# A change to a kernel

A Trainium2 kernel in Tile. Each change is traced through the code before it is run; then its result is given, and at the end why.

## The inputs

From the reference program:

~~~python
D_MODEL = 1024
BATCH = 1
SEQ = 128
DEPTH = 1
DEC_BATCH = 1
DEC_SEQ = 512
PAST_LEN = 256
GRID_W = 64
POS_BASE = 10000.0
EPS = 1e-6
HG_HEADS = 4
HG_DK = 128
HG_DV = 128
HG_WIDTH = HG_HEADS * HG_DV
HG_CHUNK = 16
SG_GROUPS = 4
SG_WIDTH = 512
SG_GROUP_DIM = SG_WIDTH // SG_GROUPS
SG_CHUNK = 128
POOL_WINDOWS = (2, 4, 8, 16)
POOL_WIDTH = 512
POOL_GROUP_DIM = POOL_WIDTH // len(POOL_WINDOWS)
N_BRANCH = 3
IN_COLS = 5 * HG_WIDTH + 2 * SG_WIDTH + POOL_WIDTH + N_BRANCH * D_MODEL
D_FF = 2816
CONV_WIDTH = 3
N_MOD = 6
kernel_name = "hybrid_hgrn2_sgmlp_pool_diffusion_step"
_drawn_inputs = setup_inputs
def setup_inputs(seed: int = 0) -> dict:
    key = jax.random.key(seed)
    ks = jax.random.split(key, 32)
    f32 = jnp.float32
    nrm = lambda k, shape, s: jax.random.normal(k, shape, f32) * s
    D = D_MODEL
    return {
        'x_prompt': nrm(ks[0], (BATCH, SEQ, D), 1.0),
        'x_sample': nrm(ks[1], (DEC_BATCH, DEC_SEQ, D), 1.0),
        'c': nrm(ks[2], (DEC_BATCH, D), 1.0),
        'state_hgrn': nrm(ks[3], (DEC_BATCH, DEPTH, 2, HG_HEADS, HG_DK, HG_DV), 0.5),
        'c_ctx': nrm(ks[4], (D,), 1.0),
        'norm_mix': 1.0 + nrm(ks[5], (DEPTH, D), 0.05),
        'norm_ffn': 1.0 + nrm(ks[6], (DEPTH, D), 0.05),
        'w_ada': nrm(ks[7], (DEPTH, D, N_MOD * D), 0.5 * D ** -0.5),
        'b_ada': nrm(ks[8], (DEPTH, N_MOD * D), 0.02),
        'w_in': nrm(ks[9], (DEPTH, D, IN_COLS), D ** -0.5),
        'lb_logits': nrm(ks[10], (DEPTH, 2, HG_WIDTH), 0.5),
        'hg_norm': 1.0 + nrm(ks[11], (DEPTH, HG_DV), 0.05),
        'w_branch_hg': nrm(ks[12], (DEPTH, HG_WIDTH, D), HG_WIDTH ** -0.5),
        'w_branch_sg': nrm(ks[13], (DEPTH, SG_WIDTH, D), SG_WIDTH ** -0.5),
        'w_branch_pool': nrm(ks[14], (DEPTH, POOL_WIDTH, D), POOL_WIDTH ** -0.5),
        'w_out': nrm(ks[15], (DEPTH, D, D), D ** -0.5),
        'sg_norm': 1.0 + nrm(ks[16], (DEPTH, SG_WIDTH), 0.05),
        'sg_w': nrm(ks[17], (DEPTH, SG_GROUPS, SG_CHUNK, SG_CHUNK), SG_CHUNK ** -0.5),
        'sg_b': 1.0 + nrm(ks[18], (DEPTH, SG_GROUPS, SG_CHUNK), 0.1),
        'pool_w': nrm(ks[19], (DEPTH, len(POOL_WINDOWS), POOL_GROUP_DIM, POOL_GROUP_DIM), POOL_GROUP_DIM ** -0.5),
        'pool_scale': 1.0 + nrm(ks[20], (DEPTH, POOL_WIDTH), 0.1),
        'ffn_up': nrm(ks[21], (DEPTH, D, 2 * D_FF), D ** -0.5),
        'ffn_conv_w': nrm(ks[22], (DEPTH, CONV_WIDTH, 2 * D_FF), CONV_WIDTH ** -0.5),
        'ffn_conv_b': nrm(ks[23], (DEPTH, 2 * D_FF), 0.02),
        'ffn_down': nrm(ks[24], (DEPTH, D_FF, D), D_FF ** -0.5),
        'final_norm': 1.0 + nrm(ks[25], (D,), 0.05),
    }
def setup_inputs(seed=0):
    import zlib
    import numpy as np
    out = dict(_drawn_inputs(seed))
    spreads = {}
    factors = {'state_hgrn': 25.202,
     'norm_ffn': 4.078,
     'hg_norm': 8.0,
     'sg_norm': 8.0,
     'sg_b': 5.271,
     'pool_scale': 4.014,
     'ffn_conv_b': 8.0}
    for name, (base, spread) in spreads.items():
        noise = np.random.default_rng([zlib.crc32(name.encode()), seed]).standard_normal(out[name].shape)
        drawn = base * np.exp(spread * noise) if base else spread * noise
        out[name] = __import__('jax').numpy.asarray(drawn.astype(out[name].dtype))
    for name, factor in factors.items():
        out[name] = (out[name] * factor).astype(out[name].dtype)
    return out
~~~

## The kernel

This version passes the check below. Parts that the changes do not touch are left out, as marked.

~~~python
from contextlib import ExitStack
import numpy as np
import concourse.bass as bass
import concourse.tile as tile
from concourse import mybir
from concourse._compat import with_exitstack
F32 = mybir.dt.float32
F32R = mybir.dt.float32r
I32 = mybir.dt.int32
AF = mybir.ActivationFunctionType
ALU = mybir.AluOpType
PSUM = bass.MemoryType.PSUM
P = 128
D = 1024
KD = D // P
TS, TP = 512, 128
T = TS + TP
NT = T // P
HALF = T // 2
GAP = 4
TF = T + GAP
H = TF // 2
DFF = 2816
NFF = DFF // P
HK = KD // 2
WBUFS = 9
NH = 4
# ... lines 28 to 31 left out
OFF_Q, OFF_FF, OFF_FB, OFF_ZI, OFF_ZG, OFF_ZU, OFF_ZV, OFF_ZP, OFF_GATE = (
# ... lines 33 to 48 left out
def block_kernel(ctx: ExitStack, tc, x_prompt, x_sample, state, w_ada, w_in, w_bhg, w_bsg,
                 w_bpool, w_out, ffn_up, ffn_down, final_norm, sg_b, params, sg_wT, pool_w,
                 ident_c, masks_c, coltab, rowtab, edge_c, gate_b,
# ... lines 52 to 54 left out
    def pool(stack, name, bufs=1, space=None, side="left"):
# ... lines 56 to 65 left out
    dram = ctx.enter_context(tc.tile_pool(name="dram", bufs=1, space=bass.MemoryType.DRAM))
# ... lines 67 to 69 left out
    ZA, ZB, ZW = 8, 8 + TS + 16, 8 + TS + 16 + TP + 8
# ... lines 71 to 75 left out
    psA = pool(psst, "psA", space=PSUM)
    psB = pool(psst, "psB", space=PSUM)
    xnT = mpool.tile([P, KD, T], F32, tag="m", name="xnT")
    xts = [spool.tile([P, D], F32, name=f"xt{i}") for i in range(NT)]
# ... lines 80 to 91 left out
    def rsqrt_mean(out, ss, n, eps=EPS):
        nc.gpsimd.tensor_scalar(out, ss, 1.0 / n, eps, op0=ALU.mult, op1=ALU.add)
        nc.gpsimd.tensor_tensor(out, out, negh[:, :ss.shape[-1]], op=ALU.pow)
    def split(hi, lo, src):
        nc.scalar.activation(hi, src, AF.Copy)
        nc.vector.tensor_tensor(lo, src, hi.bitcast(F32), op=ALU.subtract)
    def wraw(parts, nk, pl=None, bufs=4):
        raw = (pl or wpool).tile([P, 1024], F32, tag="raw", name="raw", bufs=bufs)
        n = sum(src.shape[-1] for _, src in parts)
# ... lines 101 to 104 left out
    def wpair(raw):
        nk, n = raw.shape[1:]
        return tuple(wpool.tile([P, 1024], F32R, tag="w", name=name, bufs=WBUFS)[:, 0:nk * n]
                     .rearrange("p (a b) -> p a b", a=nk) for name in ("wh", "wl"))
    def wsplit(raw):
        ws = wpair(raw)
        split(*ws, raw)
        return ws
# ... lines 113 to 116 left out
    def rows_unit(w, n, q):
        return (w, ((n * 512, 512),), 2 * q, 2)
    def unit_parts(u):
        w, spans, k0, nk = u
        at, parts = 0, []
        for c0, n in spans:
            parts.append((at, w[k0 * P:(k0 + nk) * P, c0:c0 + n].rearrange("(k p) c -> p k c", p=P)))
# ... lines 124 to 127 left out
    plan = ([rows_unit(w_in, OFF_ZI // 512, q) for q in range(4)]
            + [cols_unit(w_in, c + h * P) for h in range(NH) for c in (OFF_Q, OFF_FF, OFF_FB, OFF_ZG)]
            + [cols_unit(w_in, OFF_GATE + j * P) if what == "g" else cols_unit(w_bhg, j * P, NH)
               for what, j in HG_ORDER]
            + [rows_unit(w_out, n, q) for n in range(2) for q in range(4)]
            + [rows_unit(ffn_down, n, q) for n in range(2) for q in range(NFF // 2)])
    planned, fetched = iter(plan), []
    def fetch(n):
        while len(fetched) < n:
            u = next(planned, None)
            if u is None:
                return
            fetched.append((u, wsplit(wraw(unit_parts(u), u[3]))))
    def unit(u, ahead=2):
        fetch(1)
        got, ws = fetched.pop(0)
        assert got[1:] == u[1:] and got[0] is u[0]
        fetch(ahead)
        return ws
    def mm3(out, ws, xs, first, last, more=False):
        (wh, wl), (xh, xl) = ws, xs
        nc.tensor.matmul(out, lhsT=wh, rhs=xh, start=first, stop=False, skip_group_check=more)
        nc.tensor.matmul(out, lhsT=wh, rhs=xl, start=False, stop=False, skip_group_check=more)
        nc.tensor.matmul(out, lhsT=wl, rhs=xh, start=False, stop=last, skip_group_check=more)
    now, due = [0], []
    def later(n, fn):
        at = now[0] + n
        i = sum(d <= at for d, _ in due)
        due.insert(i, (at, fn))
# ... lines 157 to 163 left out
    def features(ps, ws, xs, spans, nk=KD):
        for i, (a, b) in spans:
            for k in range(nk):
                mm3(ps[:, i, 0:b - a], ws(k) if callable(ws) else tuple(w[:, k, :] for w in ws),
                    tuple(x[:, k, a:b] for x in xs), k == 0, k == nk - 1)
                if k % 2 == 1:
                    tick()
    def tokens(w, n, xs, tile_, done, ahead=True):
        ws = [unit(rows_unit(w, n, q), 0) for q in range(4)]
        for i in range(NT):
            ps = tile_()
            for k in range(KD):
                mm3(ps, tuple(t[:, k, i * P:(i + 1) * P] for t in xs), tuple(w[:, k % 2, :] for w in ws[k // 2]),
                    k == 0, k == KD - 1)
                if k == KD - 1:
                    done(i, ps)
                if k % 2 == 1:
                    if i == NT - 1 and ahead:
                        fetch(min(k // 2 + 1, 3))
                    tick()
    def load_x(i):
        nc.sync.dma_start(xts[i][:], x_sample[0, i * P:(i + 1) * P, :] if i < 4 else x_prompt[0])
    def load_zv(q):
        wzv[q] = wraw(unit_parts(rows_unit(w_in, OFF_ZV // 512, q)), 2)
    def load_mod(k):
        spans = ((k * P, P), (D + k * P, P))
        for k0 in (0, 4):
            araw.append(wraw(unit_parts((w_ada, spans, k0, 4)), 4, spool, RAWS))
# ... lines 192 to 208 left out
    def ada(raw, k0, ps, mixed=True):
# ... lines 210 to 224 left out
    def set_shift(sh, base, j, t):
        n = t.shape[1]
        nc.vector.tensor_tensor(sh[:, j:j + n, :], t, wide(par("b_ada", base * KD + j, n)), op=ALU.add)
    def set_scale(sc, base, gain, j, t):
        n = t.shape[1]
        jj = base * KD + j
        nc.vector.tensor_tensor(sc[:, j:j + n, :], t, wide(b1[:, jj:jj + n]), op=ALU.add)
        nc.vector.tensor_tensor(sc[:, j:j + n, :], sc[:, j:j + n, :], wide(par(gain, j, n)), op=ALU.mult)
    gscr = dram.tile([2, 2, D], F32, name="gscr")
    def load_gate(pl, n):
        g = pl.tile([P, 2, D], F32, tag="gbc", name="gbc", bufs=1)
        a = gscr[:]
        nc.sync.dma_start(g[:], bass.AP(a.tensor, a.offset + n * 2 * D, [[0, P], [D, 2], [1, D]]))
        return g
    xscr = dram.tile([TS, D], F32, name="xscr")
    ZS = ((0, (0, HALF)), (1, (HALF, T)))
    hx = (hpool.tile([P, KD, T], F32R, name="h1h"), hpool.tile([P, KD, T], F32R, name="h1l"))
    qscr = dram.tile([P, 2, HK, HALF], F32, name="qscr")
    vscr = dram.tile([P, NT, 512], F32, name="vscr")
    junk = spool.tile([P, D], F32, name="junk")
    def modulate1(k, between=lambda: None):
        full = xnT[:, k, :]
        if k == 0:
            nc.vector.tensor_scalar(full[:, 0:TS], xnT[:, k, 0:TS], sc1[:, k, 0:1], sh1[:, k, 0:1],
                                    op0=ALU.mult, op1=ALU.add)
        for v, a, b in ((0, 0, TS), (1, TS, T))[k == 0:]:
            nc.scalar.activation(full[:, a:b], xnT[:, k, a:b], AF.Identity,
                                 bias=sh1[:, k, v:v + 1], scale=sc1[:, k, v:v + 1])
        nc.scalar.activation(hx[0][:, k, :], full, AF.Copy)
        between()
        nc.vector.tensor_tensor(hx[1][:, k, :], full, hx[0][:, k, :].bitcast(F32), op=ALU.subtract)
    rs, xns, pts = {}, {}, {}
    def positions(i):
        nc.vector.tensor_tensor(xts[i][:, 0:512], xts[i][:, 0:512], pps[i][:], op=ALU.add)
        nc.vector.tensor_tensor(xts[i][:, 512:], xts[i][:, 512:], ctab[:], op=ALU.add)
    def factor(i):
# ... lines 261 to 263 left out
        rsqrt_mean(rs[i][:], ss[:], D)
    def scaled(i):
        xns[i] = spool.tile([P, D], F32, tag="xn", name="xn", bufs=3)
        nc.vector.tensor_scalar(xns[i][:], xts[i][:], rs[i][:], None, op0=ALU.mult)
    def transpose1(i):
        pts[i] = [psA.tile([P, 4, P], F32, tag="zv", name="pt", bufs=6) for hf in range(2)]
# ... lines 270 to 275 left out
    def conditioning():
# ... lines 277 to 280 left out
        nc.vector.tensor_scalar(b1[:], par("b_ada", 0, 48), 1.0, None, op0=ALU.add)
# ... lines 282 to 294 left out
    with tc.manual_schedule(engines={mybir.EngineType.Activation, mybir.EngineType.DVE, mybir.EngineType.Pool}):
        nc.scalar.activation(rowsr[:], rows_[:], AF.Copy)
        pps = [psA.tile([P, 512], F32, tag="zv", name="pp", bufs=6) for i in range(4)]
# ... lines 298 to 318 left out
        next(mods)
# ... lines 320 to 323 left out
        next(mods)
        transpose1(4)
        wh, wl = wpair(wzv[0])
        ws = wh, wl
        nc.scalar.activation(wh, wzv[0], AF.Copy)
        transposed1(4, (0,))
        def between():
            transposed1(4, (1,))
            nc.vector.tensor_tensor(wl, wzv[0], wh.bitcast(F32), op=ALU.subtract)
        modulate1(0, between)
        next(mods)
        next(mods)
    zv_ps = {i: psA.tile([P, 512], F32, tag="zv", name=f"zv{i}", bufs=6) for i in range(5)}
    for k in range(KD):
        if k % 2 == 0 and k:
            ws = wsplit(wzv[k // 2])
        if k + 3 < KD:
            load_mod(k + 3)
        if k % 2 == 0 and k + 2 < KD:
            load_zv(k // 2 + 1)
        if k == KD - 2:
            for i in range(4):
                nc.sync.dma_start(xscr[i * P:(i + 1) * P, :], xts[i][:])
            fetch(2)
        for i in range(NT):
            tok = slice(i * P, (i + 1) * P)
            if k:
                mm3(zv_ps[i][:], tuple(x[:, k, tok] for x in hx), tuple(w[:, k % 2, :] for w in ws), False, k == KD - 1)
            elif i == 0:
                for x, w in ((0, 0), (0, 1), (1, 0)):
                    for r in range(NT):
                        nc.tensor.matmul(zv_ps[r][:], lhsT=hx[x][:, k, r * P:(r + 1) * P], rhs=ws[w][:, k % 2, :],
                                         start=(x + w == 0), stop=False)
            if i == 1:
                next(mods, None)
                next(mods, None)
    lb = keep.tile([P, 8], F32, name="lb")
    lb1 = keep.tile([P, 8], F32, name="lb1")
    tc.keep_in_program_order(nc.vector.tensor_tensor(lbe[:], par("lb", 0, 8), par("lb", 0, 8), op=ALU.subtract))
    nc.gpsimd.memset(lbr[:], float(np.e))
    nc.gpsimd.tensor_tensor(lbe[:], lbr[:], lbe[:], op=ALU.pow)
    nc.vector.reciprocal(lbr[:], lbe[:])
    nc.vector.tensor_tensor(lbe[:], lbe[:], lbr[:], op=ALU.mult)
    nc.vector.tensor_tensor(lb[:], lbe[:], lbe[:], op=ALU.subtract)
    nc.vector.tensor_scalar(lb1[:], lb[:], -1.0, 1.0, op0=ALU.mult, op1=ALU.add)
    for i in range(NT):
        nc.scalar.activation(vsg[:, i, :], zv_ps[i][:], AF.Gelu_apprx_tanh)
        ss = small.tile([P, 1], F32, name="ss")
        nc.scalar.activation(junk[:, :512], vsg[:, i, :], AF.Square, accum_out=ss[:])
        rs = small.tile([P, 1], F32, name="rs")
        rsqrt_mean(rs[:], ss[:], 512)
        nc.vector.tensor_scalar(vsg[:, i, :], vsg[:, i, :], rs[:], None, op0=ALU.mult)
# ... lines 376 to 385 stand in the diff
    ps_q = pool(zps, "ps_q", bufs=5, space=PSUM)
    def px_tile(name="px"):
        return ps_px.tile([P, 2, 512], F32, tag="px", name=name)
    def q_tile():
        return ps_q.tile([P, 512], F32, tag="q", name="q")[:, 0:HALF]
    def halves(ap):
        return ap.rearrange("p (h c) -> p h c", h=2)
    x11, x12, x21, x22 = (xnT[:, a:a + HK, c:c + HALF] for a in (0, HK) for c in (0, HALF))
    zq1, zq2, zt3 = (tuple(zk.tile([P, HK, HALF], F32R, name=name + part) for part in "hl")
                     for name in ("zq1", "zq2", "zt3"))
    zq4 = tuple(x[:, 0:HK, HALF:] for x in hx)
    for n in range(2):
        nc.sync.dma_start(qscr[:, n], zq4[n].bitcast(F32))
    nc.vector.tensor_tensor(x11, x11, x12, op=ALU.subtract)
    split(zq1[0][:], zq1[1][:], x11)
    nc.vector.tensor_tensor(x12, x22, x12, op=ALU.subtract)
    nc.vector.scalar_tensor_tensor(x22, x11, -1.0, x22, op0=ALU.mult, op1=ALU.subtract)
    split(zq2[0][:], zq2[1][:], x22)
    split(zt3[0][:], zt3[1][:], x12)
    nc.vector.scalar_tensor_tensor(x21, x21, -1.0, x22, op0=ALU.mult, op1=ALU.subtract)
    split(*zq4, x21)
    z11, z21, z22 = (tuple(x[:, a:a + HK, c:c + HALF] for x in hx) for a, c in ((0, 0), (HK, 0), (HK, HALF)))
    merged = mpool.tile([P, KD, T], F32, tag="m", name="merged")
    sgw = zk.tile([P, NH, P], F32, tag="sgw", name="sgw", bufs=1)
    nc.sync.dma_start(sgw[:], sg_wT)
    sgb = zk.tile([P, NH, P], F32, name="sgb")
    nc.sync.dma_start(sgb[:], sg_b)
    edge = zk.tile([P, 4, 2, 8], F32, name="edge")
    nc.sync.dma_start(edge[:], edge_c)
    gb = zk.tile([P, 2, 256], F32, name="gb")
    nc.sync.dma_start(gb[:], gate_b)
    def branch_operand(pl, name):
        return (pl.tile([P, NH, T], F32R, tag="oh", name=name + "h", bufs=1),
# ... lines 419 to 425 stand in the diff
            yield None
        raws = [wraw(unit_parts(cols_unit(w_in, c)), KD) for c in (c0, c0 + P)]
        a11, a12, a21, a22 = (half_of(r, n) for r in raws for n in range(2))
        sm = zk.tile([P, HK * P], F32, tag="s", name="s", bufs=1)[:].rearrange("p (k c) -> p k c", k=HK)
        nc.vector.tensor_tensor(sm, a21, a22, op=ALU.add)
        nc.vector.tensor_tensor(a21, a21, a11, op=ALU.add)
        f = {}
        def put(ws, *names):
            for n, name in enumerate(names):
                f[name] = tuple(half_of(w, n) for w in ws)
        put(wsplit(raws[0]), "A11", "A12")
        nc.vector.tensor_tensor(a11, a11, sm, op=ALU.add)
        nc.vector.tensor_tensor(a12, a12, a11, op=ALU.add)
        ws = wpool.tile([P, 1024], F32R, tag="w", name="ws", bufs=WBUFS)[:].rearrange("p (k c) -> p k c", k=KD)
        f["s"] = half_of(ws, 0), half_of(ws, 1)
        split(*f["s"], sm)
        put(wsplit(raws[0]), "t", "u")
        yield f
        put(wsplit(raws[1]), "w", "A22")
        yield f
    pending = []
    def z_pair(done, extra=()):
        f = made.pop()
        extra = list(extra) + [lambda: None] * 2
        def product(bank, what, xs, first=False):
            for k in range(HK):
                mm3(bank, tuple(w[:, k, :] for w in f[what]), tuple(x[:, k, :] for x in xs),
                    first and k == 0, k == HK - 1, not first)
                if k % 2 == 1:
                    tick()
        a, b = q_tile(), q_tile()
        product(a, "A11", z11, True)
# ... lines 458 to 483 stand in the diff
            done(1, g1, a)
        pending.append(rest)
    def activated(func):
        def done(n, g, a=None):
            if n == 0:
                nc.scalar.activation(g[:], g[:], func)
            else:
                nc.scalar.activation(g[:, HALF:], g[:, HALF:], func, scale=-1.0)
                nc.scalar.activation(g[:, 0:HALF], a, func, scale=-1.0)
        return done
    def spatial(g, u):
# ... lines 495 to 501 stand in the diff
        nc.vector.tensor_tensor(mixf, mixf, u[:], op=ALU.mult)
        split(osg[0][:, g, :], osg[1][:, g, :], mixf)
    forms = pair_forms()
    made = [next(forms)]
    next(forms)
    gelu = activated(AF.Gelu_apprx_tanh)
    for g0 in (0, 2):
        def gelu_done(n, u, a=None, g0=g0):
            gelu(n, u, a)
            later(6, lambda: spatial(g0 + n, u))
# ... lines 512 to 519 stand in the diff
    scratch_ = []
    def pooling(g, z):
        w = WINDOWS[g]
        if not scratch_:
            a = wide_scratch("pooling")
            scratch_.extend(a[:, n * ZW:(n + 1) * ZW] for n in range(4))
        zp, *ws = scratch_[g % 2], scratch_[2], scratch_[3]
        for a, b in ((0, ZA), (ZA + TS, ZB), (ZB + TP, ZW)):
            nc.vector.memset(zp[:, a:b], 0.0)
        for sign, src, a, b in z:
            nc.scalar.activation(zp[:, a + ZA:b + ZA] if b <= TS else zp[:, a + ZB - TS:b + ZB - TS], src, AF.Copy,
                                 scale=sign)
        s = zp
        lo, hi = 0, ZW
        m = 1
        while m < w:
            s2 = ws[m.bit_length() % 2]
            a, b = (1, 0) if m == 1 else (m // 2, m // 2)
            lo, hi = lo + a, hi - b
            nc.vector.tensor_tensor(s2[:, lo:hi], s[:, lo - a:hi - a], s[:, lo + b:hi + b], op=ALU.add)
            s = s2
            m *= 2
        e = w // 2
        for r, c0 in ((0, ZA), (1, ZA + TS - e)):
            step = ZB - ZA if r == 0 else ZB + TP - ZA - TS
# ... lines 545 to 555 stand in the diff
        while ada_plan and len(ada_raws) < n:
            m, k = ada_plan.pop(0)
            ada_raws.append(wraw(unit_parts((w_ada, ((m * D, D),), k, 1)), 1, zk, 2))
    def ada_gate(n, ps):
        g = zk.tile([P, HK * P], F32, tag="s", name="g", bufs=1)[:, 0:256]
        nc.vector.tensor_tensor(g, ps, gb[:, n, :], op=ALU.add)
        for q in range(4):
            nc.sync.dma_start(gscr[n, :, q * 256:(q + 1) * 256], g[32 * q:32 * q + 2, :])
    def ada_rest():
        for m in (2, 5, 3, 4):
            ps = ps_px.tile([P, 256], F32, tag="ada", name="ada")[:]
            for k in range(KD):
                fetch_ada(1)
                ada(ada_raws.pop(0), k, ps, m in (3, 4))
                fetch_ada(2)
                if k == KD - 1:
                    if m in (2, 5):
                        ada_gate(m // 3, ps)
                    elif m == 3:
                        set_shift(sh2, 3, 0, per_feature(ps, KD))
                    else:
                        set_scale(sc2, 4, "norm_ffn", 0, per_feature(ps, KD))
                if k % 2 == 1:
                    yield
    rest = ada_rest()
    def products(j, w_b, o, gates, first):
        raw = wraw(unit_parts((w_b, ((j * P, 2 * P),), 0, NH)), NH)
# ... lines 583 to 589 stand in the diff
            nc.vector.tensor_tensor(halves(m if first else g[:]), ps[:, :, 0:HALF], halves(g[:]), op=ALU.mult)
            if not first:
                nc.vector.tensor_tensor(m, m, g[:], op=ALU.add)
        return [lambda n=n: columns(n) for n in range(2)]
    sigmoid = activated(AF.Sigmoid)
    def gate_pair(extra):
        gates = []
        def done(n, g, a=None):
            gates.append(g)
# ... lines 599 to 620 stand in the diff
        pending.pop(0)()
    for n in range(2):
        nc.sync.dma_start(zq4[n].bitcast(F32), qscr[:, n])
    for f in extra:
        f()
    drain()
    zps.close()
    zst.close()
    ogst = ExitStack()
    og = pool(ogst, "og")
    oh = (og.tile([P, NH, T], F32R, name="ohgh"), og.tile([P, NH, T], F32R, name="ohgl"))
    hzst = ExitStack()
    hz = pool(hzst, "hz", side="right")
    hst = ExitStack()
    hp = pool(hst, "hp", side="right")
# ... lines 636 to 642 stand in the diff
    def mm_tile(name="mm"):
        return ps_mm.tile([P, 2, 512], F32, tag="mm", name=name)
    def aux_tile(name="aux"):
        return ps_aux.tile([P, 8, P], F32, tag="aux", name=name)
    def z_cols(c0):
        ws = unit(cols_unit(w_in, c0))
        ps = mm_tile()
        features(ps, ws, hx, ZS)
        return ps
    def flat(t):
        return t[:].rearrange("p a b -> p (a b)")
    def head_inputs(h):
        q = hz.tile([P, T], F32, tag="q", name="q", bufs=1)
        tot = hz.tile([P, 2, T], F32, tag="tot", name="tot", bufs=2)
        xk = hz.tile([P, 2, T], F32, tag="xk", name="xk", bufs=2)
        gz = hz.tile([P, T], F32, tag="gz", name="gz", bufs=2)
        def sig():
            return hz.tile([P, T], F32, tag="sig", name="sig", bufs=2)
        def forget(ps, d):
            at = slice(d * NH + h, d * NH + h + 1)
            for to, sign, bias in ((tot[:, 1 - d, :], 1.0, lb[:, at]), (xk[:, d, :], -1.0, 0.0)):
                sg = sig()
                nc.scalar.activation(halves(sg[:]), ps[:, :, 0:HALF], AF.Sigmoid, scale=sign)
                nc.scalar.activation(to, sg[:], AF.Identity, scale=lb1[:, at], bias=bias)
        def silu(ps, dst, scale):
            sg = sig()
            nc.scalar.activation(halves(sg[:]), ps[:, :, 0:HALF], AF.Sigmoid)
# ... lines 670 to 675 stand in the diff
        return q, tot, xk, gz
    def head(h, q, tot, xk, gz):
        hv = slice(h * P, (h + 1) * P)
        sf = [hp.tile([P, P], F32, tag=f"sf{c}", name=f"sf{c}") for c in range(4)]
        sb = [hp.tile([P, P], F32, tag=f"sb{c}", name=f"sb{c}") for c in range(4)]
        nc.sync.dma_start(sf[0][:], state[0, 0, 0, h])
        nc.sync.dma_start(sb[3][:], state[0, 0, 1, h])
        xq = hp.tile([P, 2, T], F32, tag="xq", name="xq")
        nc.vector.tensor_tensor(xq[:], tot[:], q[:].rearrange("p (a t) -> p a t", a=1).to_broadcast([P, 2, T]),
                                op=ALU.mult)
        kd = hp.tile([P, T], F32, tag="kd", name="kd", bufs=2)
        nc.vector.tensor_tensor(kd[:], xk[:, 0, :], xk[:, 1, :], op=ALU.add)
        def scores(ck, rhs):
            px = aux_tile("scores")
            for i in range(NT):
                nc.tensor.matmul(px[:, i, :], lhsT=ck[:, i * P:(i + 1) * P], rhs=rhs(i), start=True, stop=True)
            return px
        at = hp.tile([P, NT, P], F32, tag="at", name="at")
        yield 3
        px = scores(kd, lambda i: q[:, i * P:(i + 1) * P])
        nc.vector.tensor_tensor(at[:], px[:, 0:NT, :],
                                ident[:].rearrange("p (a t) -> p a t", a=1).to_broadcast([P, NT, P]), op=ALU.mult)
        x = T
        for n, m in enumerate(LEVELS):
            ck = hp.tile([P, T], F32, tag="kd", name="ck", bufs=2)
            nc.scalar.activation(ck[:].rearrange("p (b s m) -> p b s m", s=2, m=m), level_view(xk, 0, T, m), AF.Copy)
            kv = level_view(xk, 0, T, m)
            nc.vector.tensor_tensor(kv, kv, sibling_view(tot, x + 1, -(x + 1), x, T, m), op=ALU.mult)
            yield LEVEL_TICKS[n]
            px = scores(ck, lambda i: level_view(xq, i * P, P, m))
            qv = level_view(xq, 0, T, m)
            nc.vector.tensor_tensor(qv, qv, sibling_view(tot, 1, x - 1, x, T, m), op=ALU.mult)
            nc.vector.copy_predicated(at[:], masks[:, n:n + 1, :].to_broadcast([P, NT, P]), px[:, 0:NT, :])
            x //= 2
            t2 = hp.tile([P, T >> (n % 2)], F32, tag=f"tot{n % 2}", name="tot2")
            a = tot[:]
            ev, od = (bass.AP(a.tensor, a.offset + o, [list(a.ap[0]), [2, 2 * x]]) for o in (0, 1))
            nc.vector.tensor_tensor(t2[:, 0:2 * x], ev, od, op=ALU.mult)
            tot = t2
        yield 2
        kts = []
        for d, chunks in enumerate(((0, 1, 2, 4), (1, 2, 3, 4))):
            px = aux_tile("kt")
            for n, c in enumerate(chunks):
                nc.tensor.transpose(px[:, n, :], xk[:, d, c * P:(c + 1) * P], ident[:])
            k = hp.tile([P, 4, P], F32, tag="kt", name="kt", bufs=2)
            nc.scalar.activation(k[:], px[:, 0:4, :], AF.Copy)
            kts.append((chunks, k))
        yield 2
        for d, (chunks, k) in enumerate(kts):
# ... lines 726 to 728 left out
            if d == 0:
                for c in range(3):
                    nc.vector.scalar_tensor_tensor(sf[c + 1][:], sf[c][:], tot[:, NT + c:NT + c + 1], pu[:, c, :],
                                                   op0=ALU.mult, op1=ALU.add)
            else:
                for c in (3, 2, 1):
                    nc.vector.scalar_tensor_tensor(sb[c - 1][:], sb[c][:], tot[:, c:c + 1], pu[:, c - 1, :],
                                                   op0=ALU.mult, op1=ALU.add)
            ns = hp.tile([P, P], F32, tag="ns", name="ns", bufs=2)
            nc.scalar.activation(ns[:], pu[:, 3, :], AF.Copy)
# ... lines 739 to 766 left out
    def all_heads():
        for h in range(NH):
# ... lines 769 to 772 left out
    def step():
        n = next(steps, None)
        if n is not None:
            later(n, step)
    step()
    for h in range(NH):
        ready.append(head_inputs(h))
    gates = []
    for tag in ("tot", "xk"):
        g = hz.tile([P, 2, T], F32, tag=tag, name="hgate2", bufs=2)
        gates += [g[:, 0, :], g[:, 1, :]]
    gates += [hz.tile([P, T], F32, tag=tag, name="hgate", bufs=b)[:]
              for tag, b in (("gz", 2), ("sig", 2), ("sig", 2), ("q", 1))]
    mst = ExitStack()
    for n, (what, j) in enumerate(HG_ORDER):
# ... lines 788 to 792 left out
        if what == "g":
            ps = z_cols(OFF_GATE + j * P)
            nc.scalar.activation(halves(gates[j]), ps[:, :, 0:HALF], AF.Sigmoid)
        else:
            ps, g = mm_tile(), gates[j]
            features(ps, unit(cols_unit(w_bhg, j * P, NH)), oh, ZS, NH)
            nc.vector.tensor_tensor(halves(g), ps[:, :, 0:HALF], halves(g), op=ALU.mult)
            nc.vector.tensor_tensor(merged[:, j, :], merged[:, j, :], g, op=ALU.add)
# ... lines 801 to 812 left out
    x2 = mpool.tile([P, NT, D], F32, tag="m", name="x2")
    nc.sync.dma_start(x2[:, 0:4, :], xscr[:].rearrange("(i p) d -> p i d", p=P))
    nc.sync.dma_start(x2[:, 4, :], x_prompt[0])
    x2scr = dram.tile([P, NT, D], F32, name="x2scr")
    def quarter(pl, name):
        return tuple(pl.tile([P, HK, H], F32R, tag="bf", name=name + part, bufs=6) for part in "hl")
    b11, b21, b22 = (quarter(bp, name) for name in ("b11", "b21", "b22"))
    b12 = tuple(b12p.tile([P, HK, H], F32R, name="b12" + part) for part in "hl")
    h2 = hfp.tile([P, KD, TF], F32, tag="hf", name="h2")
    nc.vector.memset(h2[:, :, TS:TS + GAP], 0.0)
    for t in b12 + b22:
        nc.vector.memset(t[:, :, TS - H:TS - H + GAP].bitcast(F32), 0.0)
    nconv = keep.tile([P, 3 * NFF], F32, name="nconv")
    nc.vector.tensor_scalar(nconv[:], par("conv_w", 3 * NFF, 3 * NFF), -1.0, None, op0=ALU.mult)
    def residual(i, n, ps, t):
        sl = slice(n * 512, (n + 1) * 512)
        nc.vector.tensor_tensor(t, ps, gate[:, i // 4, sl], op=ALU.mult)
        nc.vector.tensor_tensor(x2[:, i, sl], x2[:, i, sl], t, op=ALU.add)
# ... lines 831 to 833 left out
    def squares(i, n, sq, r):
# ... lines 835 to 837 left out
        if n == 0:
            nc.gpsimd.tensor_scalar(fh, ss[:], 1.0 / D, EPS, op0=ALU.mult, op1=ALU.add)
            return None
        rs = small.tile([P, 1], F32, name="rs")
        rsqrt_mean(rs[:], ss[:], D, fh)
        return rs
    def project(i, n, ps):
        residual(i, n, ps, hz.tile([P, T], F32, tag="gz", name="rt", bufs=2)[:, 0:512])
        xn = hz.tile([P, 2, T], F32, tag="tot", name="xn2", bufs=2)[:].rearrange("p a b -> p (a b)")[:, 0:D]
# ... lines 847 to 852 left out
        next(steps, None)
        rs = squares(i, n, xn[:, 0:512], 0)
        next(steps, None)
# ... lines 856 to 858 left out
        next(steps, None)
# ... lines 860 to 868 left out
    def transposed(i):
# ... lines 870 to 875 left out
        for c, op in ((sc2, ALU.mult), (sh2, ALU.add)):
# ... lines 877 to 890 left out
        for (hi, lo), c, src in parts:
            nc.scalar.activation(hi[:, :, c], src, AF.Copy)
# ... lines 893 to 903 left out
    def sums(p):
        s = hz.tile([P, T], F32, tag="q", name="s", bufs=1)[:, 0:512].rearrange("p (k c) -> p k c", k=HK)
        a21, a22 = (half_of(raws[p, 1], n) for n in range(2))
        nc.vector.tensor_tensor(s, a21, a22, op=ALU.add)
        nc.vector.tensor_tensor(a21, a21, half_of(raws[p, 0], 0), op=ALU.add)
        forms[p, "sum"] = s
    def sums2(p):
        a11, a12 = (half_of(raws[p, 0], n) for n in range(2))
        nc.vector.tensor_tensor(a11, a11, forms[p, "sum"], op=ALU.add)
        nc.vector.tensor_tensor(a12, a12, a11, op=ALU.add)
    def high(p, what, src, room=None):
# ... lines 915 to 919 left out
        nc.scalar.activation(hi, src, AF.Copy)
# ... lines 921 to 924 left out
    def one_form():
        return (wpool.tile([P, 1024], F32R, tag="w", name="ws", bufs=WBUFS)[:].rearrange("p (k c) -> p k c", k=KD),)
# ... lines 927 to 929 left out
    def first_unit(p):
        raws[p, 0] = up_raw(p, 0)
        if p == 0:
            room = tuple(hz.tile([P, 2, T], F32, tag="xk", name="w2", bufs=2)[:].rearrange("p a b -> p (a b)")
                         [:, 0:D].bitcast(F32R).rearrange("p (k c) -> p k c", k=KD) for _ in range(2))
            high(p, "A1", raws[p, 0], room)
            low(p, "A1")
        else:
            hi = one_form()[0]
            nc.scalar.activation(hi, raws[p, 0], AF.Copy)
            los = [hz.tile([P, T], F32, tag="sig", name="w2", bufs=2)[:, 0:512].bitcast(F32R)
                   .rearrange("p (k c) -> p k c", k=HK) for _ in range(2)]
# ... lines 942 to 944 left out
    def product(p, what, bank, xs, first=False):
        if what[0:2] == "A1":
            hi, lo = forms[p, "A1"][0:2]
            n = int(what[2])
            ws = (half_of(hi, n), lo[n] if isinstance(lo, list) else half_of(lo, n))
        elif what == "s":
            ws = of(p, "s")
        else:
            ws = of(p, *{"t": ("tu", 0), "u": ("tu", 1), "w": ("wA", 0), "A22": ("wA", 1)}[what])
        for k in range(HK):
            mm3(bank[:, 0:H], tuple(w[:, k, :] for w in ws), tuple(x[:, k, :] for x in xs),
                first and k == 0, k == HK - 1, not first)
    def early(p, n):
        if n == 0:
            banks[p, "a"] = up_tile()
            product(p, "A10", banks[p, "a"], b11, True)
        else:
            banks[p, "b"] = up_tile()
            product(p, "A11", banks[p, "b"], b21, True)
    def evacuate(p, n, bank):
        nc.scalar.activation(evs[p][:, n, :], bank[:, 0:H], AF.Copy)
    def add_to(u, bank, ev):
        nc.vector.tensor_tensor(u, bank[:, 0:H], ev, op=ALU.add)
# ... lines 968 to 974 left out
    def conv_rest(p, s):
        w0, w2 = (conv_weight(p, s, r) for r in (0, 2))
        acc, u = accs[p, s], us[p][:, s, :]
        for w, o, x in ((w0, acc[:, 1:TF], u[:, 0:TF - 1]), (w2, acc[:, 0:TF - 1], u[:, 1:TF])):
            nc.vector.scalar_tensor_tensor(o, x, w, o, op0=ALU.mult, op1=ALU.add)
    def clear_gap(p, s):
        nc.gpsimd.memset(us[p][:, s, TS:TS + GAP], 0.0)
# ... lines 982 to 994 left out
    tokens(w_out, 0, mx, up_tile, lambda i, ps: project(i, 0, ps))
    manual = ExitStack()
    manual.enter_context(tc.manual_schedule(engines={mybir.EngineType.Activation, mybir.EngineType.DVE, mybir.EngineType.Pool}))
    tokens(w_out, 1, mx, up_tile, lambda i, ps: project(i, 1, ps), False)
# ... lines 999 to 1002 left out
    q1, q2, t3, q4 = (tuple(tp.tile([P, HK, H], F32R, name=name + part) for part in "hl")
                      for name in ("q1", "q2", "t3", "q4"))
    EARLY = 3
    SEEN = TS + GAP - H
    def plain(s, half, xs):
        bank = up_tile()
        hi, lo = forms[0, ("A1", "A2")[s]][0:2]
        for n in range(2):
            for k in range(HK):
                mm3(bank[:, 0:H], (half_of(hi, n)[:, k, :], half_of(lo, n)[:, k, :]),
                    tuple(x[:, k, :] for x in xs[n]), n + k == 0, n + k == HK)
        return lambda: nc.scalar.activation(us[0][:, s, half * H:half * H + H], bank[:, 0:H], AF.Copy)
# ... lines 1015 to 1021 left out
    next(steps)
    early(1, 0)
    next(steps)
    input_sums(2, 0, SEEN)
    early(1, 1)
    next(steps)
# ... lines 1028 to 1063 left out
    def down(i, n, k, ws, piece=None):
        t0 = at_token(i)
        for c, ps in pss[i] if piece is None else [pss[i][piece]]:
            mm3(ps, tuple(t[:, t0:t0 + P] for t in parts[n, k]), tuple(w[:, k % 2, c] for w in ws),
                k == 0, k == NFF - 1)
    for p in range(1, NFF + 1):
# ... lines 1070 to 1083 left out
        if real:
            if p >= EARLY:
                early(p, 1)
            evs[p] = hz.tile([P, 4, H], F32, tag="xk", name="ev", bufs=2)
            evacuate(p, 0, banks[p, "a"])
        conv_rest(last, 0)
        if real:
            banks[p, "c"] = up_tile()
            product(p, "s", banks[p, "c"], q1, True)
# ... lines 1093 to 1099 left out
            product(p, "t", banks[p, "a"], q2)
# ... lines 1101 to 1106 left out
        if not real:
            pss = [[(slice(0, 512), up_tile())] for i in range(NT)]
            ws = unit(rows_unit(ffn_down, 0, 0), 0)
            for k in range(2):
                for i in range(NT):
                    down(i, 0, k, ws)
        if summed:
            product(last, "A22", banks[last, "a"], q4)
# ... lines 1115 to 1124 left out
        if real:
            product(p, "u", banks[p, "c"], b22)
# ... lines 1127 to 1130 left out
        if summed:
            nc.scalar.activation(us[last][:, 1, 0:H], banks[last, "a"][:, 0:H], AF.Copy)
        if nxt:
            low(p + 1, "tu")
        if real:
            product(p, "w", banks[p, "a"], t3)
# ... lines 1137 to 1148 left out
    x2 = lp.tile([P, NT, D], F32, name="x2")
    nc.sync.dma_start(x2[:], x2scr[:])
    gate = load_gate(lp, 1)
    fn = lp.tile([P, D], F32, name="fn")
# ... lines 1153 to 1160 left out
    def write(i, rs):
# ... lines 1162 to 1164 left out
        nc.scalar.activation(h0, h0, AF.Copy, scale=rs[:])
# ... lines 1166 to 1170 left out
    for at, (n, k) in enumerate(order):
# ... lines 1172 to 1175 left out
        if k == 0:
            pss = [[(slice(0, 512), up_tile())] for i in range(NT - 1)]
            pss.append([(slice(q * 256, q * 256 + 256), up_tile()[:, 0:256]) for q in range(2)])
        if k % 2 == 0:
            ws = unit(rows_unit(ffn_down, n, k // 2))
        if n == 1 and k >= NFF - LAST:
            tail.append((k, ws))
            continue
        for i in range(NT):
            down(i, n, k, ws)
            if k == NFF - 1:
                finish0(i)
    with tc.manual_schedule(engines={mybir.EngineType.Activation, mybir.EngineType.DVE, mybir.EngineType.Pool}):
        ready = None
        for i in range(NT):
            for q, (c, ps) in enumerate(pss[i]):
                for k, ws in tail:
                    down(i, 1, k, ws, q)
# ... lines 1194 to 1196 left out
                nc.vector.tensor_tensor(x2[:, i, c], x2[:, i, c], rt, op=ALU.add)
# ... lines 1198 to 1203 left out
                if q < len(pss[i]) - 1:
                    nc.gpsimd.tensor_scalar(fh, ss[:], 1.0 / D, fh, op0=ALU.mult, op1=ALU.add)
                else:
                    ready = small.tile([P, 1], F32, name="rs")
                    rsqrt_mean(ready[:], ss[:], D, fh)
# ... lines 1209 to 1213 left out
_OUTS = [("y_prompt", (1, TP, D)), ("y_sample", (1, TS, D)), ("new_state", (1, 1, 2, NH, P, P))]
def constants():
    f = np.float32
    quarter = D // 4
    omega = (f(1.0) / (f(POS_BASE) ** (np.arange(quarter, dtype=f) / f(quarter)))).astype(f)
    ac = (np.arange(P) % GRID_W).astype(f)[:, None] * omega[None, :]
    ar = np.arange(TS // GRID_W, dtype=f)[:, None] * omega[None, :]
# ... lines 1221 to 1239 left out
def layout(i):
# ... lines 1241 to 1244 left out
    parts = {"c": feat(np.concatenate([i["c"], i["c_ctx"][None]])),
# ... lines 1246 to 1249 left out
             "lb": np.moveaxis(i["lb_logits"][0].reshape(2, NH, P), -1, 0).reshape(P, -1)}
    arrays = {n: i[n] for n in ("x_prompt", "x_sample")}
    arrays["state"] = i["state_hgrn"]
    for n, s in (("w_ada", "w_ada"), ("w_in", "w_in"), ("w_bhg", "w_branch_hg"), ("w_bsg", "w_branch_sg"),
                 ("w_bpool", "w_branch_pool"), ("w_out", "w_out"), ("ffn_up", "ffn_up"), ("ffn_down", "ffn_down")):
        arrays[n] = i[s][0]
    gate_b = i["b_ada"][0].reshape(6, 4, 1, 256)[[2, 5]]
    arrays["gate_b"] = np.broadcast_to(gate_b, (2, 4, 32, 256)).reshape(2, P, 256).transpose(1, 0, 2)
    arrays["final_norm"] = np.broadcast_to(i["final_norm"], (P, D))
    arrays["sg_b"] = np.broadcast_to(i["sg_b"][0], (P, NH, P))
    arrays["params"] = np.concatenate([parts[n] for n in PK], 1)
    arrays["sg_wT"] = i["sg_w"][0].transpose(2, 0, 1)
    arrays["pool_w"] = i["pool_w"][0].transpose(1, 0, 2)
    arrays.update(constants())
    return {n: np.ascontiguousarray(a) for n, a in arrays.items()}
def kernel(**inputs):
# ... lines 1266 to 1276 left out
    return tuple(r.results[0][f"out_{n}"] for n, _ in _OUTS)
~~~

## The check

Each version is built for the chip and then run in the instruction-level simulator with its race detector on. The run must end, and the outputs must be finite and agree with the reference within bounds. A version can fail by a data race, a semaphore race, a deadlock, NaN or inf, wrong values, a read of memory that it has not written, or a refusal by the build. The simulator fills memory that was never written with NaN and refuses most reads of bytes that still belong to an earlier tile. Tile gives a tile its slot at its first write; tiles of one tag take their slots in the order in which the code first writes them, while other ready work may be reordered; a deadlock over slots is found when the kernel is built. The race detector takes semaphore waits and drains, with what follows from them, as order. Queue order serves between TensorE's matmuls and transposes, except in the row-tile case below; on another engine it does not order a compute instruction's write after an earlier compute instruction's read, whatever the distance. It also counts as data races, when nothing orders them, two engines on one PSUM bank and 32-partition quadrant, reads included; two matmuls from different row tiles of one tiling mode into one bank and quadrant; and two Pool instructions in which different Q7 cores both read or both write the same 16 partitions, the cores being counted from each operand's start partition. A wait on an engine's compute instruction covers its earlier compute instructions. Most reads of SBUF or PSUM bytes last written under another tensor's name are refused, padding included.

## Change 1, to the kernel above

~~~diff
--- before.py
+++ after.py
@@ -376,10 +376,18 @@
     st.close()
     zk = pool(zst, "zk", side="right")
     def store_v(i, ps):
-        vt = zk.tile([P, T], F32, tag="u", name="v", bufs=4)[:, 0:512]
+        vt = zk.tile([P, T], F32, tag="u", name="v", bufs=6)[:, 0:512]
         nc.scalar.activation(vt, ps, AF.Copy)
         nc.sync.dma_start(vscr[:, i, :], vt)
-    tokens(w_in, OFF_ZI // 512, hx, lambda: psA.tile([P, 512], F32, tag="zv", name="zi", bufs=6)[:], store_v, False)
+    zi_ps = [psA.tile([P, 512], F32, tag="zv", name="zi", bufs=6) for i in range(NT)]
+    for q in range(4):
+        ws = unit(rows_unit(w_in, OFF_ZI // 512, q), min(2, 3 - q))
+        for k in (2 * q, 2 * q + 1):
+            for i in range(NT):
+                mm3(zi_ps[i][:], tuple(x[:, k, i * P:(i + 1) * P] for x in hx), tuple(w[:, k % 2, :] for w in ws),
+                    k == 0, k == KD - 1)
+    for i in range(NT):
+        store_v(i, zi_ps[i][:])
     psst.close()
     zps = ExitStack()
     ps_px = pool(zps, "ps_px", bufs=1, space=PSUM)
@@ -419,7 +427,8 @@
                 pl.tile([P, NH, T], F32R, tag="ol", name=name + "l", bufs=1))
     osg = branch_operand(zk, "osg")
     zpairs = iter([OFF_ZU, OFF_ZU + 2 * P] + [OFF_GATE + D + j * P for j in range(0, KD, 2)]
-                  + [OFF_ZP, OFF_ZP + 2 * P] + [OFF_GATE + 2 * D + j * P for j in range(0, KD, 2)])
+                  + [OFF_ZP, OFF_GATE + 2 * D, OFF_ZP + 2 * P]
+                  + [OFF_GATE + 2 * D + j * P for j in range(2, KD, 2)])
     def pair_forms():
         c0 = next(zpairs, None)
         if c0 is None:
@@ -458,26 +467,26 @@
         product(b, "A12", z21, True)
         while pending:
             pending.pop(0)()
-        g0, g1 = (zk.tile([P, T], F32, tag="u", name="z", bufs=4) for _ in range(2))
-        ev = zk.tile([P, 3 * HALF], F32, tag="ev", name="ev", bufs=2)[:].rearrange("p (n t) -> p n t", n=3)
-        nc.scalar.activation(ev[:, 0, :], a, AF.Copy)
+        g0, g1 = (zk.tile([P, T], F32, tag="u", name="z", bufs=6) for _ in range(2))
+        ev = [zk.tile([P, HALF], F32, tag="ev", name="ev", bufs=4)[:] for _ in range(3)]
+        nc.scalar.activation(ev[0], a, AF.Copy)
         c = q_tile()
         product(c, "s", zq1, True)
         forms = pair_forms()
-        nc.scalar.activation(ev[:, 1, :], c, AF.Copy)
-        nc.vector.tensor_tensor(g0[:, 0:HALF], b, ev[:, 0, :], op=ALU.add)
+        nc.scalar.activation(ev[1], c, AF.Copy)
+        nc.vector.tensor_tensor(g0[:, 0:HALF], b, ev[0], op=ALU.add)
         product(a, "t", zq2)
-        nc.scalar.activation(ev[:, 2, :], a, AF.Copy)
+        nc.scalar.activation(ev[2], a, AF.Copy)
         following = next(forms)
         extra[0]()
         product(c, "u", z22)
         if following:
             next(forms)
             made.append(following)
-        nc.vector.tensor_tensor(g0[:, HALF:], c, ev[:, 2, :], op=ALU.add)
+        nc.vector.tensor_tensor(g0[:, HALF:], c, ev[2], op=ALU.add)
+        product(a, "w", zt3)
+        nc.vector.tensor_tensor(g1[:, HALF:], a, ev[1], op=ALU.add)
         done(0, g0)
-        product(a, "w", zt3)
-        nc.vector.tensor_tensor(g1[:, HALF:], a, ev[:, 1, :], op=ALU.add)
         extra[1]()
         def rest():
             product(a, "A22", zq4)
@@ -495,7 +504,7 @@
         px = px_tile()[:].rearrange("p a (b c) -> p (a b) c", c=P)
         for i in range(NT):
             nc.tensor.matmul(px[:, i, :], lhsT=vsg[:, i, g * P:(g + 1) * P], rhs=sgw[:, g, :], start=True, stop=True)
-        mix = zk.tile([P, 3 * HALF], F32, tag="ev", name="mix", bufs=2)[:, 0:T].rearrange("p (a b) -> p a b", a=NT)
+        mix = zk.tile([P, T], F32, tag="u", name="mix", bufs=6)[:].rearrange("p (a b) -> p a b", a=NT)
         bias = sgb[:, g:g + 1, :].to_broadcast([P, NT, P])
         nc.vector.scalar_tensor_tensor(mix, px[:, 0:NT, :], par("sg_norm", g), bias, op0=ALU.mult, op1=ALU.add)
         mixf = mix.rearrange("p a b -> p (a b)")
@@ -512,8 +521,8 @@
         z_pair(gelu_done)
     def pool_out(g, pooled):
         px = px_tile()
-        for h, (a, b) in ZS:
-            nc.tensor.matmul(px[:, h, 0:HALF], lhsT=pw[:, g, :], rhs=pooled[:, a:b], start=True, stop=True)
+        for h, to, z0, n in ((0, 0, ZA, HALF), (1, 0, ZA + HALF, TS - HALF), (1, TS - HALF, ZB, TP)):
+            nc.tensor.matmul(px[:, h, to:to + n], lhsT=pw[:, g, :], rhs=pooled[:, z0:z0 + n], start=True, stop=True)
         nc.scalar.activation(halves(opl[0][:, g, :]), px[:, :, 0:HALF], AF.Copy, scale=par("pool_scale", g))
         nc.vector.scalar_tensor_tensor(halves(opl[1][:, g, :]), px[:, :, 0:HALF], par("pool_scale", g),
                                        halves(opl[0][:, g, :].bitcast(F32)), op0=ALU.mult, op1=ALU.subtract)
@@ -545,11 +554,10 @@
             a = s
             view = bass.AP(a.tensor, a.offset + c0, [list(a.ap[0]), [step, 2], [1, e]])
             nc.vector.tensor_tensor(view, view, edge[:, g:g + 1, r, 0:e].to_broadcast([P, 2, e]), op=ALU.mult)
-        pooled = zk.tile([P, T], F32, tag="u", name="pooled", bufs=4)
-        for z0, a, b in ((ZA, 0, TS), (ZB, TS, T)):
-            nc.vector.scalar_tensor_tensor(pooled[:, a:b], s[:, z0:z0 + b - a], 1.0 / w, zp[:, z0:z0 + b - a],
+        for z0, n in ((ZA, TS), (ZB, TP)):
+            nc.vector.scalar_tensor_tensor(zp[:, z0:z0 + n], s[:, z0:z0 + n], 1.0 / w, zp[:, z0:z0 + n],
                                            op0=ALU.mult, op1=ALU.subtract)
-        later(8, lambda: pool_out(g, pooled))
+        later(8, lambda: pool_out(g, zp))
     ada_plan = [(m, k) for m in (2, 5, 3, 4) for k in range(KD)]
     ada_raws = []
     def fetch_ada(n):
@@ -583,7 +591,7 @@
         both = tuple(zk.tile([P, NH, 2 * P], F32R, tag="wb", name="wb", bufs=2)[:] for _ in range(2))
         split(*both, raw)
         def columns(n):
-            next(rest)
+            next(rest, None)
             ps = px_tile()
             features(ps, tuple(x[:, :, n * P:(n + 1) * P] for x in both), o, ZS, NH)
             g, m = gates[n], merged[:, j + n, :]
@@ -599,22 +607,25 @@
             sigmoid(n, g, a)
         z_pair(done, extra)
         return gates
-    extra = ()
+    idle = [lambda: next(rest)] * 2
+    extra = idle
     for j in range(0, KD, 2):
         gates = gate_pair(extra)
         extra = products(j, w_bsg, osg, gates, True)
-    for g0 in (0, 2):
-        def pool_done(n, g, a=None, g0=g0):
+    def pool_pair(g0, extra):
+        def pool_done(n, g, a=None):
             parts = [(-1.0, a, 0, HALF)] if n else [(1.0, g[:, 0:HALF], 0, HALF)]
             parts += [((1.0, -1.0)[n], g[:, x:y], x, y) for x, y in ((HALF, TS), (TS, T))]
             pooling(g0 + n, parts)
         z_pair(pool_done, extra)
-        if extra:
-            extra = ()
-            opl = branch_operand(zk, "opl")
-            pw = zk.tile([P, NH, P], F32, tag="sgw", name="pw", bufs=1)
-            nc.sync.dma_start(pw[:], pool_w)
-    for j in range(0, KD, 2):
+    pool_pair(0, extra)
+    opl = branch_operand(zk, "opl")
+    pw = zk.tile([P, NH, P], F32, tag="sgw", name="pw", bufs=1)
+    nc.sync.dma_start(pw[:], pool_w)
+    gates = gate_pair(idle)
+    pool_pair(2, idle)
+    extra = products(0, w_bpool, opl, gates, False)
+    for j in range(2, KD, 2):
         gates = gate_pair(extra)
         extra = products(j, w_bpool, opl, gates, False)
     while pending:
@@ -636,7 +647,6 @@
     masks = hp.tile([P, len(LEVELS), P], I32, name="masks")
     nc.sync.dma_start(masks[:], masks_c)
     v = hp.tile([P, NT, 512], F32, name="v")
-    nc.sync.dma_start(v[:], vscr[:])
     pst = ExitStack()
     ps_aux = pool(pst, "ps_aux", bufs=2, space=PSUM)
     ps_mm = pool(pst, "ps_mm", bufs=2, space=PSUM)
@@ -670,6 +680,8 @@
             nc.vector.scalar_tensor_tensor(halves(dst[:]), ps[:, :, 0:HALF], scale, halves(sg[:]),
                                            op0=ALU.mult, op1=ALU.mult)
         silu(z_cols(OFF_Q + h * P), q, float(P) ** -0.5)
+        if h == 0:
+            nc.sync.dma_start(v[:], vscr[:])
         forget(z_cols(OFF_FF + h * P), 0)
         forget(z_cols(OFF_FB + h * P), 1)
         silu(z_cols(OFF_ZG + h * P), gz, 1.0)
~~~

### Trace

1. The hunks, in order.
 - `store_v` takes `tag="u"` at `bufs=6`. The zi projection becomes k-outer over five `zv` PSUM tiles, with `unit(..., min(2, 3 - q))`.
 - `zpairs` is reordered: ZP, gate 2D, ZP+2P, remaining gates.
 - In `z_pair`, `u` has 6 buffers, `ev` becomes four HALF-wide slots, and `product(a, "w", zt3)` and the g1 add precede `done(0, g0)`.
 - `spatial`: `mix` moves to tag `u`.
 - `pool_out` reads padded `zp` in three matmuls, and `pooling` writes its result into `zp`.
 - `products` uses `next(rest, None)`.
 - The driver gains `idle`, `pool_pair`, and a gate pair between the two pool pairs.
 - The load of `v` moves after the first silu.

2. zi loop. Do the fetches match the plan? The first four plan entries are the zi units, and `fetch(2)` ran at k = 6. At q=0 one is popped and `fetch(2)` adds one; at q=1 the same, so all four have been fetched. At q=2 one remains and `fetch(1)` does nothing; q=3 pops the last with `fetch(0)`. Each pair takes 2 of 9 `w` slots, 8 for four units, and older pairs free as their matmuls end. The assertion in `unit` holds.

3. zi PSUM. Five `zv_ps` tiles occupy five of six slots. zi[0] takes the sixth; zi[1..4] wait for the Gelu reads of `zv_ps`, which need nothing from zi. Each tile is one full bank of 512 fp32, with `k == 0` starting its own group, so no start flag clears another group's bits. The five `u` tiles of `store_v` fit six slots.

4. `ev` and `u` rotation. A pair writes ev[0], ev[1], ev[2]; the next pair's ev[0] takes the fourth slot and its ev[1] takes the old ev[0], already read by the add into `g0[:, 0:HALF]`. For `u`, consecutive gate pairs hold four tiles. In the gelu pairs the first writes run g0, g1, mix, g0, mix, g1, six at most. No cycle appears. Space: `u` grows by 2·640·4 = 5120 B and `ev` shrinks from 7680 to 5120 B, a net 2560 B; the total cannot be formed from the printed lines.

5. Moved `w` product. Bank `a` holds A11, t, then w. `g1[:, HALF:] = a + ev[1]` reads after w, and `rest` then adds A22 in the same bank. Hardware allows synchronized mid-group reads, as the Trainium skill's PSUM page states. `done(0, g0)` follows both halves of g0 being written.

6. `pool_out` indices. Bank 0 receives zp[ZA:ZA+320]; bank 1 receives 192 columns from ZA+320, then 128 columns from ZB at offset 192. 192+128 = 320 = HALF. The second start clears the bits of bank 1 but not its data, and nothing accumulates there afterwards. This closes. `zp` of group g is `scratch_[g % 2]`; it is overwritten by pooling(g+2) two pairs later, after pool_out(g) is traced. The in-place operation reads and writes the same elements.

7. `rest` count. `ada_rest` yields 4·4 = 16 times. Calls: idle 2, three sg products in the gate pairs 6, the fourth in pool_pair(0) 2, idle gate pair 2, idle pool pair 2, giving 14. The next two columns reach 16, and further ones take the `None` default. No StopIteration escapes.

8. Order of `zpairs` against the driver: ZU, ZU+2P, four gates, ZP for pool_pair(0), gate 2D for j=0, ZP+2P for pool_pair(2), then j = 2, 4, 6. It matches.

9. `opl` against `osg`. Both are made by `branch_operand`, tags `oh` and `ol`, `bufs=1`, so opl inherits osg's slots at its first write. pool_out(0) is queued at `done(0)` of pool_pair(0); the last osg columns add 4 ticks, then A11 and A12 of the next pair add 4, so it fires after the osg reads and after `opl` is bound. This closes.

10. Is all of `opl` written before `products(0, w_bpool, opl, ...)` reads it? That list becomes `extra` of the gate pair j=2. Its trace, with HK = 4 giving 2 ticks per product:
 - A11 (2), A12 (2), then `pending` runs pool_pair(2)'s `rest`: A22 (2), then `done(1)`.
 - `done(1)` calls pooling(3), which does `later(8, lambda: pool_out(g, zp))`. Call this tick 0.
 - s gives ticks 1, 2; t gives ticks 3, 4; then `extra[0]()` runs `columns(0)`.
 
 pool_out(2), queued at the end of pool_pair(2), has had 2+2+2+2 = 8 ticks by the end of s, so group 2 is in place.

11. Inside `columns(0)`, `features(..., o, ZS, NH)` walks k = 0..3 in both spans and ticks after k=1 and k=3. Span 0 reads `opl[:, 3, 0:320]` at k=3 before tick 6. Span 1 reads `opl[:, 3, 320:640]` at k=3 before tick 8. pool_out(3), due at tick 8, can be traced only after that last matmul. Group 3 is therefore read before its only writer appears. Could something tick sooner? `next(rest, None)` runs `ada`, whose body is left out, as is `tick`; no printed line ticks there. In the old order a full gate pair stood between: s, t, u and w gave 8 ticks before its products.

12. What those bytes hold. opl's slots were claimed by pool_out(0), so groups 0 to 2 are opl's own. Group 3 was last written as osg's group 3. The dependency follows program order, so no wait toward the later pool_out(3) is made for this read. The read meets bytes that still belong to an earlier tile.

13. The `v` load still precedes head 0's use: head_inputs(0) traces it before returning the inputs, and `vscr` was written long before. This closes.

14. Weighing. Slots, indices and the generator count hold. The early read of opl group 3 follows from the trace order on every schedule, subject only to the unseen `ada` and `tick`. The forecast is a refused read of another tile's bytes, ahead of any comparison of values.

Verdict before the run: it reads memory that it has not written, or goes out of bounds (chance of passing: 14 in 100).

### Result

The version read memory that it had not written, or went out of bounds.

~~~text
RuntimeError: Attempt to read data for sbuf tensor oplh_2344 (id: 280) accessed memory that's potentially conflicting with
  - osgh_1031 (line 426, id: 122)
~~~

## Trying a fix

Steps 10 to 12 found it: `oplh_2344` is `opl`'s high half, read at group 3 while its slot still holds `osgh_1031`. `pool_out(3)`, due after 8 ticks, must be traced within the 4 ticks before `extra[0]()`. Groups 0 to 2 keep 8; group 0 needs it until `opl` is bound.

~~~diff
--- before.py
+++ after.py
@@ -558,5 +558,5 @@
             nc.vector.scalar_tensor_tensor(zp[:, z0:z0 + n], s[:, z0:z0 + n], 1.0 / w, zp[:, z0:z0 + n],
                                            op0=ALU.mult, op1=ALU.subtract)
-        later(8, lambda: pool_out(g, zp))
+        later(3 if g == 3 else 8, lambda: pool_out(g, zp))
     ada_plan = [(m, k) for m in (2, 5, 3, 4) for k in range(KD)]
     ada_raws = []
~~~

From `pooling(3)`, s and t give 4 ticks, so `pool_out(3)` is traced inside t, after `pool_out(2)` at the end of s and before `columns(0)`. Its `px` tile comes earlier in the order; its inputs need only A22 and earlier work, so no slot cycle is seen. No space is added. What remains is the left-out `tick`, and a second fault in the moved `v` load or the padded pooling that the refused read hid. Chance of passing: 85 in 100.

The patched version passed the check.

The run confirms that tracing `pool_out(3)` ahead of `columns(0)` is enough for the check; the patched version was not run on a chip. The patch cures the fault: the write now precedes its reader. It relied on the left-out `tick` firing entries when due. Group 0 does not need all of its 8 ticks: by the printed lines it needs more than the 4 that the last `osg` columns add before `opl` is bound. The patch gives up 5 ticks of distance between `pooling(3)` and its matmuls. Calling both `columns(0)` and `columns(1)` from `extra[1]` would be another place to mend, since s, t, u and w give 8 ticks before it (not run).

## Why change 1 failed

The deciding rule is the stated check's: most reads of bytes that still belong to an earlier tile are refused, and this matmul's read is one of them. Tile orders a read behind writers already traced, so one deferred past its reader gives no wait. Before the change, the gate pair for j=0 ran between the second pool pair and `products(0, w_bpool, ...)`, and its ticks let the deferred write go first. By the code a chip would be harmed: those matmuls would multiply `osg` values (not run).

The trace in hindsight. The forecast was right, and steps 10 to 12 decided it; those steps hold. Step 11 leaned on `tick` and the body of `ada`, both left out; the result, with the passing patch that moved only group 3's write, settles that nothing fired the deferred write earlier. The failing run stopped at this read, so it did not settle the later places, such as the load of `v`. The patched version ran to the end with these unchanged and passed, which shows no second fault that the check can see behind the first, though no run tested those hunks alone.

To carry over. When a reordering shortens the distance between a write deferred by a tick count and its consumer, count the ticks up to the consumer's first read of what that write supplies, especially where a tile takes over another's slot.
